# A change to a kernel

A Trainium2 kernel in Tile. Each change is traced through the code before it is run; then its result is given, and at the end why.

## The inputs

From the reference program:

~~~python
D_MODEL = 1024
BATCH = 1
SEQ = 512
DEPTH = 1
N_MEM = 256
RMS_EPS = 1e-6
GN_EPS = 1e-5
ATT_HEADS = 8
ATT_HEAD_DIM = 64
ATT_WIDTH = ATT_HEADS * ATT_HEAD_DIM
ROT_DIM = ATT_HEAD_DIM // 4
ROPE_THETA = 500000.0
DILATED_PATTERNS = ((128, 1), (512, 4), (2048, 16))
RET_HEADS = 4
RET_HEAD_DIM = 128
RET_WIDTH = RET_HEADS * RET_HEAD_DIM
RET_CHUNK = 128
RET_ROPE_THETA = 10000.0
MIX_WIDTH = ATT_WIDTH + RET_WIDTH
IN_PROJ_WIDTH = 3 * ATT_WIDTH + 4 * RET_WIDTH
XATT_HEADS = 4
XATT_HEAD_DIM = D_MODEL // XATT_HEADS
FFN_HIDDEN = -(-(8 * D_MODEL) // (3 * 256)) * 256
GRID_W = 64
CTX_LEN = 256
EPS = 1e-6
N_MOD = 6
GDN_HEADS = 8
GDN_DK = 128
GDN_DV = 128
GDN_CONV = 5
GDN_CHUNK = 64
DT_MIN = 0.001
DT_MAX = 0.1
GDN_QKV_W = GDN_HEADS * (2 * GDN_DK + GDN_DV)
MLA_HEADS = 8
MLA_Q_LORA = 384
MLA_KV_LORA = 256
MLA_NOPE = 128
MLA_ROPE = 64
MLA_V = 128
MLA_QK = MLA_NOPE + MLA_ROPE
Q_BLOCK = 128
ROPE_THETA_2 = 10000.0
ROPE_AXIS = MLA_ROPE // 2
D_FF = 4 * D_MODEL
def setup_inputs(seed=0):
    out = dict(first_inputs(seed))
    for name, value in second_inputs(seed + 1).items():
        if name != "x":
            out[name + "_2"] = value
    return out
def setup_inputs(seed=0):
    import zlib
    import numpy as np
    out = dict(_drawn_inputs(seed))
    spreads = {}
    factors = {'ret_gn_g': 2.725,
     'ctx_2': 5.697,
     'b_mod_2': 7.742,
     'norm_attn_2': 8.0,
     'norm_mlp_2': 8.0,
     'gdn_out_norm_2': 8.0,
     'mla_q_a_norm_2': 8.0,
     'mla_kv_a_norm_2': 8.0,
     'w_uq_2': 2.993,
     'q_norm_2': 8.0,
     'k_norm_2': 8.0}
    for name, (base, spread) in spreads.items():
        noise = np.random.default_rng([zlib.crc32(name.encode()), seed]).standard_normal(out[name].shape)
        drawn = base * np.exp(spread * noise) if base else spread * noise
        out[name] = jnp.asarray(drawn.astype(out[name].dtype))
    for name, factor in factors.items():
        out[name] = (out[name] * factor).astype(out[name].dtype)
    return out
~~~

## The kernel

This version passes the check below. Parts that the changes do not touch are left out, as marked.

~~~python
import math
from contextlib import ExitStack
import numpy as np
import concourse.bass as bass
import concourse.tile as tile
from concourse import mybir
F32 = mybir.dt.float32
F32R = mybir.dt.float32r
BF = mybir.dt.bfloat16
AF = mybir.ActivationFunctionType
OP = mybir.AluOpType
AX = mybir.AxisListType
PSUM = bass.MemoryType.PSUM
P = 128
D = 1024
T = 512
NEG = -1.0e30
PHASE_A = dict(a=((4, 18), (2, 14)))
PHASE_B = dict(a=((3, 15), (2, 8)), w=((3, 4), (2, 7), (1.5, 4), (1, 3)))
PHASE_C = dict(a=((6, 6), (4, 4), (3, 3), (2, 3)), t=((3, 3), (2, 8)))
PHASE_D = dict(a=((4, 21), (2, 20)))
BANKS_A = dict(pt=2, sc=3, fl=1)
BANKS_B = dict(pt=2, sc=4)
BANKS_C = dict(pt=1, sc=3, pa=2)
# ... lines 25 to 28 left out
    def tab(rot, theta):
        inv = np.float32(theta) ** (-(np.arange(0, rot, 2, dtype=np.float32) / np.float32(rot)))
        ang = (pos[:, None] * inv[None, :].astype(np.float32)).astype(np.float64)
        return np.cos(ang).astype(np.float32), np.sin(ang).astype(np.float32)
    def tok(a):
        return np.ascontiguousarray(a.reshape(4, 128, -1).transpose(1, 0, 2))
# ... lines 35 to 63 left out
class Kernel:
    def __init__(self, ctx, tc, ap):
        self.ctx, self.tc, self.nc, self.ap = ctx, tc, tc.nc, ap
        e = ctx.enter_context
        self.const = e(tc.tile_pool(name="const", bufs=1))
        self.wp = e(tc.tile_pool(name="wp", bufs=2))
        self.xt = e(tc.tile_pool(name="xt", bufs=1))
        self.tmp = e(tc.tile_pool(name="tmp", bufs=2))
        self.fill_stack = ExitStack()
        self.fill = self.fill_stack.enter_context(tc.tile_pool(name="fill", bufs=1, side="right"))
        self.xs_stack = ExitStack()
        self.xs = self.xs_stack.enter_context(tc.tile_pool(name="xs", bufs=1))
        self.dram = e(tc.tile_pool(name="dram", bufs=1, space=bass.MemoryType.DRAM))
        self.pg = e(tc.tile_pool(name="pgp", bufs=2, space=PSUM))
# ... lines 78 to 80 left out
        self.mhalf = self.const.tile([128, 8], F32, name="mhalf")
        self.nc.gpsimd.memset(self.mhalf, -0.5)
    def psum(self, **banks):
        if getattr(self, "ps", None) is not None:
            self.ps_stack.close()
        self.ps_stack = ExitStack()
        self.ps = self.ps_stack.enter_context(self.tc.tile_pool(name="ps", bufs=1, space=PSUM, reuse_waits="tile"))
        self.banks = banks
    def bank(self, shape, tag):
        if tag == "pg":
            return self.pg.tile(shape, F32, name=tag)
        return self.ps.tile(shape, F32, name=tag, bufs=self.banks[tag])
    def phase(self, **sizes):
        if getattr(self, "pages", None) is not None:
            self.phase_stack.close()
        self.phase_stack = ExitStack()
        self.pages = None
        if sizes:
            self.pages = self.phase_stack.enter_context(self.tc.tile_pool(name="pages", bufs=1, reuse_waits="tile"))
        self.sizes = {k: sorted(v) for k, v in sizes.items()}
    def page(self, shape, dtype=F32, s="a"):
        n = 4 * math.prod(shape)
        for kib, bufs in self.sizes[s]:
            if n <= kib * 1024:
                tag = f"{s}{int(kib * 1024)}"
                return self.pages.tile([128] + list(shape), dtype, name=tag, tag=tag, bufs=bufs)
        raise ValueError(n)
    def load_const(self, name, shape, page=False):
        t = self.page(shape[1:]) if page else self.const.tile(shape, F32, name=name)
        self.nc.sync.dma_start(t, self.ap[name])
        return t
    def brow(self, src, n=D):
        t = self.page([n])
        a = bass.AP(tensor=src.tensor, offset=src.offset, ap=[[0, 128], [1, n]])
        self.nc.sync.dma_start(t, a)
        return t
    def split(self, hi, lo, src, scale=None):
        nc = self.nc
        if scale is None:
            nc.scalar.activation(hi, src, AF.Copy)
            nc.vector.tensor_tensor(lo, src, hi.bitcast(F32), op=OP.subtract)
        else:
            nc.scalar.activation(hi, src, AF.Copy, scale=scale)
            nc.vector.scalar_tensor_tensor(lo, src, scale, hi.bitcast(F32), op0=OP.mult, op1=OP.subtract)
    def weights(self, w, k0, kt, f0, fn, again=0):
# ... lines 126 to 128 left out
        for g in range(0, kt, kg):
            n = min(kg, kt - g)
            r0 = (k0 + g) * 128
            raw = self.wp.tile([128, n, fn], F32, name="wraw", bufs=2)
# ... lines 133 to 136 left out
            hi = self.wp.tile([128, n, fn], F32R, name="whi", bufs=2)
            lo = self.wp.tile([128, n, fn], F32R, name="wlo", bufs=2)
# ... lines 139 to 142 left out
    def mm3(self, out, a, b, start, stop):
        mm = self.nc.tensor.matmul
        mm(out, a[0], b[0], start=start, stop=False)
        mm(out, a[0], b[1], start=False, stop=False)
        mm(out, a[1], b[0], start=False, stop=stop)
    def rstd(self, ss, n, eps, tag="rstd"):
        g = self.nc.gpsimd
        w = ss.shape[1]
        t = self.tmp.tile([128, w], F32, name=tag + "m")
        g.tensor_scalar(t, ss, 1.0 / n, eps, op0=OP.mult, op1=OP.add)
        r = self.tmp.tile([128, w], F32, name=tag)
        g.tensor_tensor(r, t, self.mhalf[:, :w], op=OP.pow)
        return r
    def sumsq(self, src, tag="ss"):
        junk = self.tmp.tile([128, D], BF, name="junk", bufs=1)[:, :src.shape[-1]]
        ss = self.tmp.tile([128, 1], F32, name=tag)
        self.nc.scalar.activation(junk, src, AF.Square, accum_out=ss)
        return ss
    def xT_tiles(self, nk=8, n=T):
        hi = self.xt.tile([128, nk, n], F32R, name="xhi")
        lo = self.xt.tile([128, nk, n], F32R, name="xlo")
        return hi, lo
    def norm_T(self, xt, t, XT, gB):
        nc = self.nc
        r = self.rstd(self.sumsq(xt), D, 1e-6)
        xn = self.page([D])
        nc.vector.scalar_tensor_tensor(xn, xt, r, gB, op0=OP.mult, op1=OP.mult)
        for g in range(2):
            pt = self.bank([128, 4, 128], "pt")
            for k in range(4):
                nc.tensor.transpose(pt[:, k], xn[:, (4 * g + k) * 128:(4 * g + k + 1) * 128], self.ident)
            s = (slice(None), slice(4 * g, 4 * g + 4), slice(t * 128, t * 128 + 128))
            self.split(XT[0][s], XT[1][s], pt)
    def pre(self, g):
        gB = self.brow(g)
        XT = self.xT_tiles()
        for t in range(4):
            self.norm_T(self.x[t], t, XT, gB)
        return self.by_k(XT)
    def proj_tok(self, X, w, f0, nt=4, fn=256, W=None):
        kt = len(X)
        W = W or self.weights(w, 0, kt, f0, fn)
        for t2 in range(nt // 2):
            ps = self.bank([128, 2, fn], "pg")
            for i in range(2):
                t = 2 * t2 + i
                for k in range(kt):
                    a = [v[:, t * 128:t * 128 + 128] for v in X[k]]
                    self.mm3(ps[:, i], a, W[k], k == 0, k == kt - 1)
            yield t2, ps
    def proj_feat(self, X, w, f0, nf=2, n=T):
        kt = len(X)
        W = self.weights(w, 0, kt, f0, nf * 128)
        for f in range(nf):
            ps = self.bank([128, n], "pg")
            for k in range(kt):
                a = [v[:, f * 128:f * 128 + 128] for v in W[k]]
                self.mm3(ps, a, X[k], k == 0, k == kt - 1)
            yield f, ps
    def out_proj(self, YT, w, k0, sink):
        kt = len(YT)
        for c in range(4):
            ps = [self.bank([128, 256], ("sc", "pg")[t % 2]) for t in range(4)]
            W = []
            for g in range(0, kt, 4):
# ... lines 208 to 214 left out
                W = []
            for t in range(4):
                sink(c, t, ps[t])
    def post(self, g, add=None):
# ... lines 219 to 221 left out
        ss = [self.tmp.tile([128, 4], F32, name=f"yss{t}", bufs=1) for t in range(4)]
        def take(c, t, p):
            cs = slice(c * 256, c * 256 + 256)
            junk = self.tmp.tile([128, 256], BF, name="yjunk", bufs=1)
            if add is None:
                nc.scalar.activation(junk, p, AF.Square, accum_out=ss[t][:, c:c + 1])
                nc.vector.tensor_tensor(y[t][:, cs], p, gB[:, cs], op=OP.mult)
            else:
                a = add[t][:, cs]
                nc.vector.tensor_tensor(a, p, a, op=OP.add)
                nc.scalar.activation(junk, a, AF.Square, accum_out=ss[t][:, c:c + 1])
                nc.gpsimd.tensor_tensor(a, a, gB[:, cs], op=OP.mult)
        def end():
            for t in range(4):
                s1 = self.tmp.tile([128, 1], F32, name="yss")
                nc.vector.tensor_reduce(s1, ss[t], AX.X, OP.add)
                r = self.rstd(s1, D, 1e-6)
                nc.vector.scalar_tensor_tensor(self.x[t], y[t], r, self.x[t], op0=OP.mult, op1=OP.add)
        return take, end
    @staticmethod
    def by_k(XT):
        return [[v[:, k] for v in XT] for k in range(8)]
    def rope(self, v, tab, hn, half):
        nc = self.nc
        n = 2 * half
        for t0 in (0, 2):
            a, b = self.page([2, hn, n]), self.page([2, hn, n])
            vt = v[:, t0:t0 + 2]
            def tb(i, j):
                return tab[:, t0:t0 + 2, None, i:j].to_broadcast([128, 2, hn, j - i])
            nc.vector.tensor_tensor(a, vt[..., :n], tb(0, n), op=OP.mult)
            nc.vector.tensor_tensor(b[..., :half], vt[..., half:n], tb(n, n + half), op=OP.mult)
            nc.vector.tensor_tensor(b[..., half:], vt[..., :half], tb(n + half, 2 * n), op=OP.mult)
            nc.vector.tensor_tensor(vt[..., :n], a, b, op=OP.add)
    def to_feat(self, v, c0):
        pt = self.bank([128, 4, 128], "pt")
        for t in range(4):
            self.nc.tensor.transpose(pt[:, t], v[:, t, c0:c0 + 128], self.ident)
        r = self.page([512], F32R), self.page([512], F32R)
        self.split(r[0], r[1], pt.rearrange("p a b -> p (a b)"))
        return r
    def mixer(self):
        nc, ap = self.nc, self.ap
        XT = self.pre(ap["pre_mix_g"])
# ... lines 266 to 269 left out
        cnt = self.load_const("cnt", [128, 512], True)
        def proj(f0, func=AF.Copy):
            t = self.page([4, 256])
            for t2, ps in self.proj_tok(XT, w, f0):
                nc.scalar.activation(t[:, 2 * t2:2 * t2 + 2], ps, func)
            return t
        rg = [proj(3072 + c * 256, AF.Silu) for c in range(2)]
        def dilated(q, k, v, h0):
            for h in range(4):
# ... lines 279 to 283 left out
                den = self.tmp.tile([128, 4], F32, name="aden")
                for i in range(4):
# ... lines 286 to 290 left out
                    mx = self.tmp.tile([128, 1], F32, name="amx")
                    nc.vector.tensor_tensor_reduce(pr[:, :n], sc[:, :n], cmask[:, c0:], 1.0, NEG, OP.add, OP.max, accum_out=mx)
                    nm = self.tmp.tile([128, 1], F32, name="anm")
# ... lines 294 to 303 left out
                rd = self.tmp.tile([128, 4], F32, name="ard")
                nc.vector.reciprocal(rd, den)
                sq = self.page([4, 64])
                ss = self.tmp.tile([128, 4], F32, name="ass")
# ... lines 308 to 315 left out
        def retention(q, k, v, c):
            for hh in range(2):
# ... lines 318 to 334 left out
                mv = self.tmp.tile([128, 4, 2], F32, name="rmv")
                for t in range(4):
                    bs = self.tmp.tile([128, 6], F32, name="rbs")
                    nc.vector.bn_stats(bs, po[:, t])
                    nc.vector.bn_aggr(mv[:, t], bs)
                va = self.tmp.tile([128, 4], F32, name="rva")
                nc.gpsimd.tensor_scalar(va, mv[:, :, 1], 1e-5, None, op0=OP.add)
                r = self.tmp.tile([128, 4], F32, name="rr")
# ... lines 343 to 359 left out
        YT = self.xT_tiles()
# ... lines 361 to 368 left out
    def memory(self):
        nc, ap = self.nc, self.ap
        gB = self.brow(ap["mem_norm_g"])
        MT = [self.page([4, 256], F32R) for _ in range(4)]
# ... lines 373 to 382 left out
        M = [[MT[k // 4 * 2 + i][:, k % 4] for i in range(2)] for k in range(8)]
        w = ap["w_kv_mem"][0]
        K, V = [], []
        for h in range(4):
            W = self.weights(w, 0, 8, h * 256, 256)
# ... lines 388 to 394 left out
        for h in range(4):
            W = self.weights(w, 0, 8, D + h * 256, 256)
# ... lines 397 to 404 left out
    def cross(self):
        nc, ap = self.nc, self.ap
        K, V = self.memory()
        XT = self.pre(ap["pre_mem_g"])
        OT = []
        def queries(h):
            q = [self.page([2, 512], F32R) for _ in range(2)]
            for f, ps in self.proj_feat(XT, ap["w_q_mem"][0], h * 256):
                self.split(q[0][:, f], q[1][:, f], ps)
            return q
        def attend(h, q):
            pT = [self.page([2, 512], F32R) for _ in range(2)]
            pts = [self.bank([128, 4, 128], "pt") for _ in range(2)]
            for t2 in range(2):
# ... lines 419 to 423 left out
                mx = self.tmp.tile([128, 2], F32, name="xmx")
                nc.vector.tensor_reduce(mx, sc, AX.X, OP.max)
                nm = self.tmp.tile([128, 2], F32, name="xnm")
                nc.vector.tensor_scalar(nm, mx, -1.0 / 16, None, op0=OP.mult)
                p = self.page([2, 256])
                l = self.tmp.tile([128, 2], F32, name="xl")
                for i in range(2):
                    nc.scalar.activation(p[:, i], sc[:, i], AF.Exp, bias=nm[:, i:i + 1], scale=1.0 / 16, accum_out=l[:, i:i + 1])
                rl = self.tmp.tile([128, 2], F32, name="xrl")
# ... lines 433 to 455 left out
    def swiglu(self):
        nc, ap = self.nc, self.ap
        XT = self.pre(ap["pre_ffn_g"])
        w, wd = ap["w_gate_up"][0], ap["w_down"][0]
        y = [self.page([D]) for _ in range(4)]
        def hidden(f0, nf):
            out, sg = [], []
            for f, ps in self.proj_feat(XT, w, f0 * 128, nf):
                g = self.page([512])
                nc.scalar.activation(g, ps, AF.Silu)
                sg.append(g)
            for f, ps in self.proj_feat(XT, w, 2816 + f0 * 128, nf):
                nc.vector.tensor_tensor(sg[f], sg[f], ps, op=OP.mult)
                h = self.page([2, 512], F32R)
                self.split(h[:, 0], h[:, 1], sg[f])
                out.append([h[:, 0], h[:, 1]])
            return out
        def keep(c, t, p):
            nc.scalar.activation(y[t][:, c * 256:c * 256 + 256], p, AF.Copy)
        H = []
# ... lines 476 to 479 left out
        H = []
# ... lines 481 to 485 left out
    def dbg(self, name, t):
        if name in self.ap:
            self.nc.sync.dma_start(self.ap[name], t)
    def rows_T(self, srcs, tag, func=None, eng=None, pool=None):
        nc = self.nc
        n = sum(k for _, k in srcs)
        r = (pool or self.tmp).tile([128, 128], F32, name="rows" + (tag if pool else "r"), bufs=1)[:n]
# ... lines 493 to 501 left out
    def cols(self, srcs, tag, pool=None, eng=None):
        pt = self.rows_T(srcs, tag, None, eng, pool)
        c = (pool or self.const).tile([128, pt.shape[1]], F32, name=tag)
        self.nc.vector.tensor_copy(c, pt)
        return c
    def modulation_inputs(self):
        nc, ap = self.nc, self.ap
        pt = self.rows_T([(ap["c_2"], 8), (ap["c_ctx_2"], 8)], "crow", AF.Silu, nc.scalar, self.fill)
        cs = self.fill.tile([128, 8, 32], F32, name="cs")
        nc.gpsimd.memset(cs, 0.0)
        nc.vector.tensor_copy(cs[:, :, :2], pt.rearrange("p (v k) -> p k v", v=2))
        bm = self.cols([(ap["b_mod_2"], 48)], "bmod", self.fill, nc.scalar)
        self.mod_in = cs, bm
    def modulation(self):
        nc, ap = self.nc, self.ap
        cs, bm = self.mod_in
        mods = self.mods = self.const.tile([128, 48, 2], F32, name="mods")
        w = ap["w_mod_2"][0]
        self.modrow = {}
        for j in range(6):
            ps = self.bank([128, 256], "fl")
            for k in range(8):
                raw = self.fill.tile([128, 1024], F32, name="fraw", bufs=3)
# ... lines 525 to 527 left out
            m = self.fill.tile([128, 256], F32, name="fm")
# ... lines 529 to 536 left out
            if j in (2, 5):
                pr = self.bank([8, 128], "fl")
                nc.tensor.transpose(pr, mods[:, 8 * j:8 * j + 8, 0], self.ident)
                r = self.fill.tile([8, 128], F32, name="fr")
                nc.vector.tensor_copy(r, pr)
                d = self.modrow[j] = self.dram.tile([8, 128], F32, name=f"modrow{j}")
                nc.scalar.dma_start(d, r)
    def gain_shift(self, g, sh, sc, v, tag):
        a = self.const.tile([128, 8], F32, name=tag)
        self.nc.vector.scalar_tensor_tensor(a, self.mods[:, sc * 8:sc * 8 + 8, v], 1.0, g, op0=OP.add, op1=OP.mult)
        return a, self.mods[:, sh * 8:sh * 8 + 8, v]
# ... lines 548 to 567 left out
    def prepare(self):
# ... lines 569 to 572 left out
        self.hc = self.hc_stack.enter_context(self.tc.tile_pool(name="hc", bufs=1, side="right", reuse_waits="tile"))
        def cols(srcs, tag):
            return self.cols([(ap[nm], n) for nm, n in srcs], tag, None, nc.scalar)
# ... lines 576 to 579 left out
        HC = [self.hc.tile([128, 4, 256], F32R, name="hc", tag=f"hc{i}") for i in range(4)]
# ... lines 581 to 593 left out
        self.sel = con.tile([64, 16], F32R, name="sel16")
        s0 = self.tmp.tile([64, 16], F32, name="sel0", bufs=1)
        nc.scalar.dma_start(s0, ap["sel16"])
        nc.scalar.activation(self.sel, s0, AF.Copy)
        self.ones = con.tile([128, 1], F32, name="ones")
        nc.gpsimd.memset(self.ones, 1.0)
        self.idb = con.tile([128, 128], BF, name="idb")
# ... lines 601 to 603 left out
        self.msk = con.tile([128, 2, 128], BF, name="gmask")
        nc.vector.tensor_scalar(self.msk, tri[:, :2], -1.0, -NEG, op0=OP.add, op1=OP.mult)
    def second(self):
# ... lines 607 to 610 left out
        HC = self.HC
        XT = self.xT_tiles()
        xd = self.dram.tile([T, D], F32, name="xd")
        self.store_x(xd)
        self.mod_T(self.x, *self.gsx, lambda k: [XT[i][:, k] for i in range(2)])
        H = self.by_k(XT)
# ... lines 617 to 619 left out
        self.hb = self.hb_stack.enter_context(self.tc.tile_pool(name="hb", bufs=1, side="right", reuse_waits="tile"))
# ... lines 621 to 623 left out
        GD = self.dram.tile([8, 128, 512], F32, name="gd")
        def gates(j, take):
            for f in range(4):
                for i, ps in self.proj_feat(H, w, 4832 + 1024 * j + f * 256):
                    p = self.page([512])
                    nc.scalar.activation(p, ps, AF.Sigmoid)
                    take(2 * f + i, p)
        def tail():
            self.latent = self.mla_latent(H, HC, w)
            gates(0, lambda i, p: nc.scalar.dma_start(GD[i], p))
        OD = self.gdn(H, HC, w, tail)
# ... lines 635 to 637 left out
        MD = self.mla(*self.latent)
        SM = {}
# ... lines 640 to 645 left out
        def branch(src, wb, gate):
            X = []
# ... lines 648 to 660 left out
        def gate0(i):
            p = self.page([512])
            nc.sync.dma_start(p, GD[i])
            return p
        A = branch(OD, "w_branch_gdn_2", gate0)
        B = branch(MD, "w_branch_mla_2", SM.__getitem__)
        Y = []
# ... lines 668 to 673 left out
        def residual(m):
            mB = self.brow(self.modrow[m])
            def sink(c, t, ps):
                cs = slice(c * 256, c * 256 + 256)
                u = self.page([256])
                nc.vector.tensor_tensor(u, ps, mB[:, cs], op=OP.mult)
                nc.gpsimd.tensor_tensor(self.x[t][:, cs], self.x[t][:, cs], u, op=OP.add)
            return sink
        self.out_proj(Y, ap["w_out_2"][0], 0, residual(2))
        XT = self.xT_tiles()
        self.mod_T(self.x, *self.gsm, lambda k: [XT[i][:, k] for i in range(2)])
        H = self.by_k(XT)
        sink = residual(5)
        k0 = 0
        for n in (12, 12, 8):
            R = []
# ... lines 690 to 699 left out
    def rope2(self, v, tab, n):
        nc = self.nc
        a, b = self.page([n, 64]), self.page([n, 64])
        v4, b4 = (x.rearrange("p t (s h i) -> p t s h i", s=2, h=2) for x in (v, b))
        si = tab[:, :, 64:].rearrange("p t (s h i) -> p t s h i", s=2, h=2)
        nc.vector.tensor_tensor(a, v, tab[:, :, :64], op=OP.mult)
        for h in range(2):
            nc.vector.tensor_tensor(b4[:, :, :, h], v4[:, :, :, 1 - h], si[:, :, :, h], op=OP.mult)
        nc.vector.tensor_tensor(v, a, b, op=OP.add)
    def mla_latent(self, H, HC, w):
# ... lines 710 to 713 left out
        rot = con.tile([128, 64], F32, name="rotg")
        nm = ap["k_norm_2"]
        nc.sync.dma_start(rot, bass.AP(tensor=nm.tensor, offset=nm.offset + 128, ap=[[0, 128], [1, 64]]))
        ropx = con.tile([128, 4, 128], F32, name="ropx")
        nc.sync.dma_start(ropx, ap["ropx"])
        Z = [self.page([704]) for _ in range(6)]
        for f0, fn in ((0, 256), (256, 256), (512, 192)):
            W = self.weights(w, 0, 8, 4128 + f0, fn)
# ... lines 722 to 725 left out
        kr = con.tile([128, 6, 64], F32, name="kr")
        ssr = con.tile([128, 6], F32, name="ssr")
        CQ = [con.tile([128, 2, 512], F32R, name="cq", tag=f"inv{k}") for k in range(3)]
        CKV = [[self.hc.tile([128, 768], F32R, name="ckv", tag=f"hc{2 * k + i}") for i in range(2)] for k in range(2)]
        for t in range(6):
# ... lines 731 to 736 left out
            junk = self.tmp.tile([128, D], BF, name="junk", bufs=1)
# ... lines 738 to 752 left out
        ropq = con.tile([128, 512], F32, name="ropq", tag="ropx")
        nc.scalar.dma_start(ropq, ap["ropq"])
        gq = con.tile([128, 1], F32, name="gq")
# ... lines 756 to 760 left out
    def mla(self, CQ, CKV, kr, ssr, ropq):
        nc, ap = self.nc, self.ap
        act, dve, mm = nc.scalar.activation, nc.vector, nc.tensor.matmul
        gq, gk = self.gains
        MD = self.dram.tile([8, 128, 512], F32, name="md")
# ... lines 766 to 770 left out
        KR = self.page([2, 768], F32R)
# ... lines 772 to 777 left out
        def roots(parts, n, extra, eps, tag):
            pq = self.bank([128, n], "pt")
            for t in range(n):
                for i, v in enumerate(parts):
                    d = v.shape[0]
                    mm(pq[:, t:t + 1], v[:, t * 128:t * 128 + 128], self.ones[:d], start=i == 0, stop=i == len(parts) - 1)
            ss = self.tmp.tile([128, n], F32, name=tag + "s")
            if extra is None:
                dve.tensor_copy(ss, pq)
            else:
                dve.tensor_tensor(ss, pq, extra, op=OP.add)
            return self.rstd(ss, *eps, tag)
        VP, WP = {}, {}
        def inputs(h):
            if h % 2 == 0:
                WP[0] = self.weights(ap["w_ukv_2"][0], 0, 2, h * 256, 512)
            W = self.weights(ap["w_uq_2"][0], 0, 3, h * 192, 256, 64)
# ... lines 795 to 797 left out
            QN = self.page([2, 512], F32R)
# ... lines 799 to 808 left out
            QR = self.page([2, 512], F32R)
            self.split(QR[:, 0], QR[:, 1], f)
            rq = roots([sqn, sqr[:64]], 4, None, (1, 192e-6), "mq")
            nrq = self.tmp.tile([128, 4], F32, name="mnq")
            nc.gpsimd.tensor_scalar(nrq, rq, -1.0, None, op0=OP.mult)
            KT = self.page([2, 768], F32R)
# ... lines 815 to 843 left out
        def attend(h, QN, QR, rq, nrq, KT, rkB):
            V = VP.pop(h)
            o = self.page([512], s="t")
            for t2 in range(2):
                p2 = []
                for i in range(2):
                    t = 2 * t2 + i
                    ts = slice(t * 128, t * 128 + 128)
                    m2 = self.tmp.tile([128, 2], F32, name="mm2", bufs=4)
# ... lines 853 to 859 left out
                    nm = self.tmp.tile([128, 1], F32, name="mnm", bufs=4)
                    dve.scalar_tensor_tensor(nm, m2[:, 0:1], m2[:, 1:2], nrq[:, t:t + 1], op0=OP.max, op1=OP.mult)
                    l = self.tmp.tile([128, 1], F32, name="ml2", bufs=4)
                    act(p, p, AF.Exp, bias=nm, scale=rq[:, t:t + 1], accum_out=l)
                    rl = self.tmp.tile([128, 1], F32, name="mrl", bufs=4)
# ... lines 865 to 867 left out
                PT = []
# ... lines 869 to 886 left out
    def gdn_gates(self, H, HC, w):
        nc, ap = self.nc, self.ap
        W = self.weights(w, 0, 8, 4096, 32)
        lg = self.page([768])
        for X, n, o in ((HC, 256, 0), (H, 512, 256)):
# ... lines 892 to 898 left out
        par = self.tmp.tile([128, 2, 16], F32, name="gpar", bufs=1)
        for i, nm in enumerate(("gdn_dt_bias_2", "gdn_a_log_2")):
            nc.sync.dma_start(par[:, i], bass.AP(tensor=ap[nm].tensor, offset=ap[nm].offset, ap=[[0, 128], [1, 16]]))
        C = [128, 6, 16]
        def bc(a):
            return a[:, None, :].to_broadcast(C)
        def new(n):
            return self.const.tile(C, F32, name=n)
        g = {n: new("g_" + n) for n in ("nb", "egc", "negc", "gl", "bd")}
        x, y, lb = (self.tmp.tile(C, F32, name=n, bufs=1) for n in ("gx", "gy", "gb"))
        nc.vector.tensor_copy(x, pt[:, :, :16])
        nc.vector.scalar_tensor_tensor(y, x, -1.0, x, op0=OP.mult, op1=OP.max)
        nc.scalar.activation(y, y, AF.Exp, scale=-1.0)
        nc.scalar.activation(y, y, AF.Ln, bias=1.0)
        nc.vector.scalar_tensor_tensor(lb, x, 0.0, y, op0=OP.min, op1=OP.subtract)
        nc.vector.tensor_tensor(x, pt[:, :, 16:], bc(par[:, 0]), op=OP.add)
        nc.vector.scalar_tensor_tensor(y, x, -1.0, x, op0=OP.mult, op1=OP.max)
        nc.scalar.activation(y, y, AF.Exp, scale=-1.0)
        nc.scalar.activation(y, y, AF.Ln, bias=1.0)
        nc.vector.scalar_tensor_tensor(x, x, 0.0, y, op0=OP.max, op1=OP.add)
# ... lines 919 to 926 left out
        gp = self.page([6, 64])
        nc.gpsimd.memset(gp, 0.0)
        for d in range(2):
            sl = slice(8 * d, 8 * d + 8)
            nc.vector.tensor_copy(gp[:, :, 8 * d:8 * d + 8], pc[:, d])
            nc.vector.tensor_copy(gp[:, :, 32 + 8 * d:40 + 8 * d], pc[:, d])
# ... lines 933 to 939 left out
        rg = self.const.tile([64, 768], F32R, name="rg")
        for a, n in ((0, 4), (4, 2)):
# ... lines 942 to 944 left out
            pr = pr.rearrange("p a b -> p (a b)")
            c = slice(a * 128, (a + n) * 128)
            nc.scalar.activation(rg[:, c], pr, AF.Copy)
            nc.vector.tensor_tensor(rg[32:, c], pr[32:], rg[32:, c].bitcast(F32), op=OP.subtract)
        g["rows"] = rg
        return g
    def gdn(self, H, HC, w, tail):
        nc, ap = self.nc, self.ap
        mm, act, dve = nc.tensor.matmul, nc.scalar.activation, nc.vector
        con = self.const
        sel, cw, onw, ones, idb, msk = self.sel, self.convw, self.onw, self.ones, self.idb, self.msk
        X, L, Y = (self.hb.tile([128, 32, 32], F32, name="inv", tag=f"inv{k}") for k in range(3))
        tm = [con.tile([128, 136], F32, name=f"invt{v}") for v in range(2)]
        nc.gpsimd.memset(X, 0.0)
        def conv(ps, tile):
            raw, acc = (self.page([sum(p.shape[1] for p in ps)]) for _ in range(2))
            o = 0
            for p in reversed(ps):
                n = p.shape[1]
                act(raw[:, o:o + n], p, AF.Copy)
                act(acc[:, o:o + n], p, AF.Copy, scale=cw[:, 48 + tile:49 + tile])
                for i in (0, 1, 3, 4):
                    wi = cw[:, 24 * i + tile:24 * i + tile + 1]
# ... lines 968 to 971 left out
                o += n
            act(acc, acc, AF.Silu)
            return acc, raw
        def product(W, X, f, n, tag):
            ps = self.bank([128, n], tag)
            for k in range(8):
                self.mm3(ps, [v[:, f * 128:f * 128 + 128] for v in W[k]], X[k], k == 0, k == 7)
            return ps
        def ahead(f0):
            W = self.weights(w, 0, 8, f0, 256)
            return W, [product(W, HC, f, 256, "sc") for f in range(2)]
        def feat(f0, both, first=None):
            W, pc = first or (None, None)
            W = W or self.weights(w, 0, 8, f0, 256)
            for f in range(2):
                r = [product(W, H, f, 512, "pg")]
                if both:
                    r.append(pc[f] if pc else product(W, HC, f, 256, "pg"))
                yield r
        def turn(src, dst, n=6):
            for a, m in ((0, min(n, 4)), (4, n - 4)):
                if m > 0:
                    pt = self.bank([128, m, 128], "pt")
                    for t in range(m):
                        nc.tensor.transpose(pt[:, t], src[:, (a + t) * 128:(a + t) * 128 + 128], self.ident)
                    act(dst[:, a:a + m], pt, AF.Copy)
        OD = self.dram.tile([8, 128, 512], F32, name="od")
        def inputs(pair):
# ... lines 1000 to 1007 left out
            for c, raw in kc:
                kt = self.page([6, 128])
                turn(c, kt)
                ss = self.tmp.tile([128, 6], F32, name="kss")
                for t in range(6):
                    act(raw[:, t * 128:t * 128 + 128], kt[:, t], AF.Square, accum_out=ss[:, t:t + 1])
                r.append(self.rstd(ss, 1, 1e-6, "krs"))
                ktok.append(kt)
# ... lines 1016 to 1022 left out
            for q, sq in qc:
                qT.append(q)
                act(sq, q, AF.Square)
                pq = self.bank([128, 4], "pt")
                for t in range(4):
                    mm(pq[:, t:t + 1], sq[:, t * 128:t * 128 + 128], ones, start=True, stop=True)
                s1 = self.tmp.tile([128, 4], F32, name="qss")
                dve.tensor_copy(s1, pq)
# ... lines 1031 to 1036 left out
        def states(pair, qT, sq_, kT, ktok, vtok):
            h0 = 2 * pair
            E, M = {}, {}
            for h in range(2):
                pg = [self.bank([128, n, 128], "sc") for n in (2, 4)]
                pk = self.bank([128, 4, 128], "sc")
                for c in range(6):
                    k = kT[h][:, c]
                    mm(pg[c >= 2][:, c - 2 * (c >= 2)], k, k, start=True, stop=True)
                    if c >= 2:
                        mm(pk[:, c - 2], k, qT[h][:, (c - 2) * 128:(c - 1) * 128], start=True, stop=True)
                for d in range(2):
                    i = d * 8 + h0 + h
                    ec, e = self.page([2, 128], s="w"), self.page([4, 128], s="w")
                    for a, n in ((0, 2), (2, 4)):
                        pe = self.bank([128, n, 128], "sc" if a else "pt")
                        pf = pe.rearrange("p a b -> p (a b)")
                        mm(pf, sel[:, i:i + 1].to_broadcast([64, 128]), g["rows"][:, a * 128:(a + n) * 128], start=True, stop=False)
                        mm(pe, idb, msk[:, d, None, :].to_broadcast([128, n, 128]), start=False, stop=True)
                        for c in range(n):
                            act((e if a else ec)[:, c], pe[:, c], AF.Exp, bias=g["nb"][:, a + c, i:i + 1])
                    m = self.page([6, 128], s="w")
                    dve.tensor_tensor(m[:, :2], ec, pg[0], op=OP.mult)
                    dve.tensor_tensor(m[:, 2:], e, pg[1], op=OP.mult)
                    dve.tensor_tensor(e, e, pk, op=OP.mult)
                    for b in range(4):
                        q = 32 * (2 * d + b // 2)
                        act(X[q:q + 32, 12 * h + b % 2:12 * h + 12:2], m[32 * b:32 * b + 32, :, 32 * b:32 * b + 32], AF.Copy)
                    E[h, d], M[h, d] = e, m
            dve.transpose(L[:64], X[:64].rearrange("p n i -> p i n"))
            dve.transpose(L[64:].rearrange("p a b -> p b a"), X[64:].rearrange("p n i -> p i n"))
            nc.gpsimd.memset(Y, 0.0)
            nc.gpsimd.memset(Y.rearrange("p a b -> p (a b)")[:, ::33], 1.0)
            for j in range(31):
                n = 31 - j
                vs = [(v, (j + 2 - v) // 2, slice(v, j + 1, 2)) for v in range(min(2, j + 1))]
                for v, w, b in vs:
                    t_ = tm[v][:, :n * w].rearrange("p (a b) -> p a b", a=n)
                    dve.tensor_tensor(t_, L[:, j + 1:, j:j + 1].to_broadcast([128, n, w]), Y[:, j:j + 1, b].to_broadcast([128, n, w]), op=OP.mult)
                for v, w, b in vs:
                    t_ = tm[v][:, :n * w].rearrange("p (a b) -> p a b", a=n)
                    dve.tensor_tensor(Y[:, j + 1:, b], Y[:, j + 1:, b], t_, op=OP.subtract)
            R1, R2 = X, L
            dve.transpose(R1.rearrange("p n b -> p b n"), Y.rearrange("p a b -> p b a"))
            dve.transpose(R2.rearrange("p n a -> p a n"), Y)
            def blk(b):
                return slice(32 * b, 32 * b + 32)
            D2 = range(2)
            pairs = [[(2 * p + d, 2 * p + 1 - d) for p in D2] for d in D2]
            h1 = [slice(64 * d, 64 * d + 64) for d in D2]
            h2 = h1[::-1]
            for h in D2:
                m, TT = [M[h, d] for d in D2], [self.page([6, 64], s="w") for d in D2]
                for d in D2:
                    Rt, Ru = (R1, R2) if d == 0 else (R2, R1)
                    def diag(R, b):
                        q = 32 * (2 * d + b // 2)
                        return R[q:q + 32, 12 * h + b % 2:12 * h + 12:2]
                    for b in range(4):
                        act(m[d][blk(b), :, blk(b)], diag(Ru, b), AF.Copy)
                    for b in ((0, 1, 2), (3, 2, 1))[d]:
                        act(TT[d][blk(b), :, blk(b % 2)], diag(Rt, b), AF.Copy)
                    z = (0, 1) if d == 0 else (3, 0)
                    act(TT[d][blk(z[0]), :, blk(z[1])], diag(Rt, z[0]), AF.Copy, scale=0.0)
                pa, P = [self.bank([128, 6, 32], "sc") for d in D2], [self.page([6, 32], s="w") for d in D2]
                for c in range(6):
                    for p in D2:
                        for d in D2:
                            b1, b2 = pairs[d][p]
                            mm(pa[d][blk(b2), c], m[d][blk(b1), c, blk(b2)], TT[d][blk(b1), c, blk(b1 % 2)], start=True, stop=True)
                for d in D2:
                    for b1, b2 in pairs[d]:
                        dve.tensor_copy(P[d][blk(b2)], pa[d][blk(b2)])
                pb = [self.bank([128, 6, 64], "sc") for d in D2]
                for c in range(6):
                    for d in D2:
                        b1, b2 = pairs[d][d]
                        mm(pb[d][blk(b2), c, 32:], m[d][blk(b2), c, blk(b2)], P[d][blk(b2), c], start=True, stop=True)
                for c in range(6):
                    for p in D2:
                        for d in D2:
                            b1, b2 = pairs[d][p]
                            mm(pb[d][blk(b1), c, :32], P[d][blk(b2), c], m[d][blk(b2), c, blk(b2)], start=True, stop=True)
                for d in D2:
                    b1, b2 = pairs[d][d]
                    dve.tensor_scalar(TT[d][blk(b2), :, blk(b1 % 2)], pb[d][blk(b2), :, 32:], -1.0, None, op0=OP.mult)
                    for b1, b2 in pairs[d]:
                        act(m[d][blk(b1), :, blk(b2)], pb[d][blk(b1), :, :32], AF.Copy, scale=-1.0)
                pa, P = [self.bank([128, 6, 64], "sc") for d in D2], [self.page([6, 64], s="w") for d in D2]
                for c in range(6):
                    for d in D2:
                        mm(pa[d][h2[d], c], m[d][h1[d], c, h2[d]], TT[d][h1[d], c], start=True, stop=True)
                for d in D2:
                    dve.tensor_copy(P[d][h2[d]], pa[d][h2[d]])
                pb = [self.bank([128, 6, 64], "sc") for d in D2]
                for c in range(6):
                    for d in D2:
                        mm(pb[d][h1[d], c], P[d][h2[d], c], m[d][h2[d], c, h2[d]], start=True, stop=True)
                for d in D2:
                    act(m[d][h1[d], :, h2[d]], pb[d][h1[d]], AF.Copy, scale=-1.0)
            S = self.page([4, 128], s="w")
            O = [self.page([4, 128], s="w") for h in range(2)]
            for s in range(6):
                st = []
                for h in range(2):
                    cs = (s, (1, 0, 5, 4, 3, 2)[s])
                    st.append([(d, cs[d], d * 8 + h0 + h, S[:, 2 * h + d]) for d in range(2)])
                kv = [self.bank([128, 2, 2, 128], "sc") for h in range(2)]
                po = [None, None]
                r, vd, vn, u = ({} for _ in range(4))
                for h in range(2):
                    for d, c, i, St in st[h]:
                        if s:
                            mm(kv[h][:, d, 0], kT[h][:, c], St, start=True, stop=True)
                        if s >= 2:
                            mm(kv[h][:, d, 1], qT[h][:, (c - 2) * 128:(c - 1) * 128], St, start=True, stop=True)
                for h in range(2):
                    for d, c, i, St in st[h]:
                        r[h, d] = vtok[h][:, c]
                        if s:
                            r[h, d] = self.hb.tile([128, 128], F32, name="gr", bufs=4)
                            dve.scalar_tensor_tensor(r[h, d], kv[h][:, d, 0], g["negc"][:, c, i:i + 1], vtok[h][:, c], op0=OP.mult, op1=OP.add)
                        if s >= 2:
                            u[h, d] = self.hb.tile([128, 128], F32, name="gou", bufs=4)
                            act(u[h, d], kv[h][:, d, 1], AF.Copy, scale=g["egc"][:, c, i:i + 1])
                for h in range(2):
                    for d, c, i, St in st[h]:
                        mm(kv[h][:, d, 0], M[h, d][:, c], r[h, d], start=True, stop=True)
                for h in range(2):
                    for d, c, i, St in st[h]:
                        if s < 5:
                            vd[h, d] = self.hb.tile([128, 128], F32, name="gvd", bufs=4)
                            dve.tensor_scalar(vd[h, d], kv[h][:, d, 0], g["bd"][:, c, i:i + 1], None, op0=OP.mult)
                        if s >= 2:
                            vn[h, d] = self.hb.tile([128, 128], F32, name="gvn", bufs=4)
                            act(vn[h, d], kv[h][:, d, 0], AF.Copy)
                for h in range(2):
                    po[h] = self.bank([128, 2, 2, 128], "sc")
                    for d, c, i, St in st[h]:
                        if s < 5:
                            mm(po[h][:, d, 1], ktok[h][:, c], vd[h, d], start=True, stop=True)
                    for d, c, i, St in st[h]:
                        if s >= 2:
                            mm(po[h][:, d, 0], E[h, d][:, c - 2], vn[h, d], start=True, stop=True)
                for h in range(2):
                    for d, c, i, St in st[h]:
# ... lines 1183 to 1186 left out
                    for d, c, i, St in st[h]:
                        if s >= 2:
                            o = O[h][:, c - 2]
                            if s >= 4:
                                nc.gpsimd.tensor_tensor(o, o, u[h, d], op=OP.add)
                                dve.tensor_tensor(o, o, po[h][:, d, 0], op=OP.add)
                            else:
                                dve.tensor_tensor(o, u[h, d], po[h][:, d, 0], op=OP.add)
            return O
        def output(pair, O, sq_):
            h0 = 2 * pair
            zp = []
            for ps, in feat(3072 + pair * 256, False):
                z = self.page([512])
                act(z, ps, AF.Silu)
                zp.append(z)
            for h in range(2):
                o = O[h]
                t4 = [self.tmp.tile([128, 4], F32, name=f"on{j}") for j in range(3)]
                for t in range(4):
                    junk = self.tmp.tile([128, D], BF, name="junk", bufs=1)[:, :128]
                    act(junk, o[:, t], AF.Square, accum_out=t4[0][:, t:t + 1])
                dve.tensor_tensor(t4[1], sq_[h], sq_[h], op=OP.mult)
                dve.tensor_tensor(t4[1], t4[1], t4[0], op=OP.mult)
# ... lines 1211 to 1222 left out
        for pair in range(4):
            O = states(pair, *inp)
            sq_ = inp[1]
            if pair < 3:
                inp = inputs(pair + 1)
            else:
                tail()
            output(pair, O, sq_)
        return OD
    def load_x(self, src, pages=True):
        self.x = [self.page([D]) if pages else self.xs.tile([128, D], F32, name=f"x{t}") for t in range(4)]
        for t in range(4):
            self.nc.sync.dma_start(self.x[t], src[t * 128:t * 128 + 128])
    def store_x(self, dst):
        for t in range(4):
            self.nc.scalar.dma_start(dst[t * 128:t * 128 + 128], self.x[t])
def build(ctx, tc, ap, stages=("mixer",)):
    ctx.enter_context(tc.manual_schedule(engines={mybir.EngineType.SP}))
    K = Kernel(ctx, tc, ap)
# ... lines 1242 to 1251 left out
_INS = [
# ... lines 1253 to 1258 left out
_STAGES = ("mixer", "cross", "swiglu", "second")
def kernel(**inputs):
# ... lines 1261 to 1268 left out
    for name, a in arrays.items():
        ap[name.split("_", 1)[1]] = nc.dram_tensor(name, a.shape, mybir.dt.from_np(a.dtype), kind="ExternalInput").ap()
    ap["out"] = nc.dram_tensor("out_0_dram", (1, T, D), F32, kind="ExternalOutput").ap()
# ... lines 1272 to 1276 left out
~~~

## The check

Each version is built for the chip and then run in the instruction-level simulator with its race detector on. The run must end, and the outputs must be finite and agree with the reference within bounds. A version can fail by a data race, a semaphore race, a deadlock, NaN or inf, wrong values, a read of memory that it has not written, or a refusal by the build. The simulator fills memory that was never written with NaN and refuses most reads of bytes that still belong to an earlier tile. Tile gives a tile its slot at its first write; tiles of one tag take their slots in the order in which the code first writes them, while other ready work may be reordered; a deadlock over slots is found when the kernel is built.

## Change 1, to the kernel above

~~~diff
--- before.py
+++ after.py
@@ -1036,6 +1036,10 @@
             return qT, sq_, kT, ktok, vtok
         def states(pair, qT, sq_, kT, ktok, vtok):
             h0 = 2 * pair
+            D2 = range(2)
+            lane = {(h, d): slice(12 * h + 6 * d, 12 * h + 6 * d + 6) for h in D2 for d in D2}
+            def blk(b):
+                return slice(32 * b, 32 * b + 32)
             E, M = {}, {}
             for h in range(2):
                 pg = [self.bank([128, n, 128], "sc") for n in (2, 4)]
@@ -1060,11 +1064,13 @@
                     dve.tensor_tensor(m[:, 2:], e, pg[1], op=OP.mult)
                     dve.tensor_tensor(e, e, pk, op=OP.mult)
                     for b in range(4):
-                        q = 32 * (2 * d + b // 2)
-                        act(X[q:q + 32, 12 * h + b % 2:12 * h + 12:2], m[32 * b:32 * b + 32, :, 32 * b:32 * b + 32], AF.Copy)
+                        xb, mb = X[blk(b), lane[h, d]], m[blk(b), :, blk(b)]
+                        if d == 0:
+                            act(xb, mb, AF.Copy)
+                        else:
+                            dve.transpose(xb, mb)
                     E[h, d], M[h, d] = e, m
-            dve.transpose(L[:64], X[:64].rearrange("p n i -> p i n"))
-            dve.transpose(L[64:].rearrange("p a b -> p b a"), X[64:].rearrange("p n i -> p i n"))
+            dve.transpose(L, X.rearrange("p n i -> p i n"))
             nc.gpsimd.memset(Y, 0.0)
             nc.gpsimd.memset(Y.rearrange("p a b -> p (a b)")[:, ::33], 1.0)
             for j in range(31):
@@ -1079,61 +1085,58 @@
             R1, R2 = X, L
             dve.transpose(R1.rearrange("p n b -> p b n"), Y.rearrange("p a b -> p b a"))
             dve.transpose(R2.rearrange("p n a -> p a n"), Y)
-            def blk(b):
-                return slice(32 * b, 32 * b + 32)
-            D2 = range(2)
             pairs = [[(2 * p + d, 2 * p + 1 - d) for p in D2] for d in D2]
             h1 = [slice(64 * d, 64 * d + 64) for d in D2]
             h2 = h1[::-1]
+            V, TT, pa, P, pb = ([None, None] for _ in range(5))
             for h in D2:
-                m, TT = [M[h, d] for d in D2], [self.page([6, 64], s="w") for d in D2]
-                for d in D2:
-                    Rt, Ru = (R1, R2) if d == 0 else (R2, R1)
-                    def diag(R, b):
-                        q = 32 * (2 * d + b // 2)
-                        return R[q:q + 32, 12 * h + b % 2:12 * h + 12:2]
-                    for b in range(4):
-                        act(m[d][blk(b), :, blk(b)], diag(Ru, b), AF.Copy)
-                    for b in ((0, 1, 2), (3, 2, 1))[d]:
-                        act(TT[d][blk(b), :, blk(b % 2)], diag(Rt, b), AF.Copy)
-                    z = (0, 1) if d == 0 else (3, 0)
-                    act(TT[d][blk(z[0]), :, blk(z[1])], diag(Rt, z[0]), AF.Copy, scale=0.0)
-                pa, P = [self.bank([128, 6, 32], "sc") for d in D2], [self.page([6, 32], s="w") for d in D2]
+                V[h] = [[R[:, lane[h, d]] for R in ((R1, R2), (R2, R1))[d]] for d in D2]
+                pa[h] = self.bank([128, 6, 32], "sc")
                 for c in range(6):
                     for p in D2:
                         for d in D2:
                             b1, b2 = pairs[d][p]
-                            mm(pa[d][blk(b2), c], m[d][blk(b1), c, blk(b2)], TT[d][blk(b1), c, blk(b1 % 2)], start=True, stop=True)
+                            mm(pa[h][blk(b2), c], M[h, d][blk(b1), c, blk(b2)], V[h][d][0][blk(b1), c], start=True, stop=True)
+                P[h] = self.page([6, 32], s="w")
+                dve.tensor_copy(P[h], pa[h])
+            for h in D2:
+                TT[h] = self.page([6, 64], s="w")
                 for d in D2:
-                    for b1, b2 in pairs[d]:
-                        dve.tensor_copy(P[d][blk(b2)], pa[d][blk(b2)])
-                pb = [self.bank([128, 6, 64], "sc") for d in D2]
+                    b1, b2 = pairs[d][d]
+                    nc.gpsimd.memset(TT[h][blk(b1), :, blk(b2 % 2)], 0.0)
+                    for b in (b1, b2):
+                        nc.gpsimd.tensor_copy(TT[h][blk(b), :, blk(b % 2)], V[h][d][0][blk(b)])
+                    for b in range(4):
+                        act(M[h, d][blk(b), :, blk(b)], V[h][d][1][blk(b)], AF.Copy)
+                pb[h] = self.bank([128, 6, 64], "sc")
                 for c in range(6):
                     for d in D2:
                         b1, b2 = pairs[d][d]
-                        mm(pb[d][blk(b2), c, 32:], m[d][blk(b2), c, blk(b2)], P[d][blk(b2), c], start=True, stop=True)
+                        mm(pb[h][blk(b2), c, 32:], V[h][d][1][blk(b2), c], P[h][blk(b2), c], start=True, stop=True)
                 for c in range(6):
                     for p in D2:
                         for d in D2:
                             b1, b2 = pairs[d][p]
-                            mm(pb[d][blk(b1), c, :32], P[d][blk(b2), c], m[d][blk(b2), c, blk(b2)], start=True, stop=True)
+                            mm(pb[h][blk(b1), c, :32], P[h][blk(b2), c], V[h][d][1][blk(b2), c], start=True, stop=True)
                 for d in D2:
                     b1, b2 = pairs[d][d]
-                    dve.tensor_scalar(TT[d][blk(b2), :, blk(b1 % 2)], pb[d][blk(b2), :, 32:], -1.0, None, op0=OP.mult)
+                    dve.tensor_scalar(TT[h][blk(b2), :, blk(b1 % 2)], pb[h][blk(b2), :, 32:], -1.0, None, op0=OP.mult)
                     for b1, b2 in pairs[d]:
-                        act(m[d][blk(b1), :, blk(b2)], pb[d][blk(b1), :, :32], AF.Copy, scale=-1.0)
-                pa, P = [self.bank([128, 6, 64], "sc") for d in D2], [self.page([6, 64], s="w") for d in D2]
+                        act(M[h, d][blk(b1), :, blk(b2)], pb[h][blk(b1), :, :32], AF.Copy, scale=-1.0)
+            for h in D2:
+                pa[h] = self.bank([128, 6, 64], "sc")
                 for c in range(6):
                     for d in D2:
-                        mm(pa[d][h2[d], c], m[d][h1[d], c, h2[d]], TT[d][h1[d], c], start=True, stop=True)
-                for d in D2:
-                    dve.tensor_copy(P[d][h2[d]], pa[d][h2[d]])
-                pb = [self.bank([128, 6, 64], "sc") for d in D2]
+                        mm(pa[h][h2[d], c], M[h, d][h1[d], c, h2[d]], TT[h][h1[d], c], start=True, stop=True)
+                P[h] = self.page([6, 64], s="w")
+                dve.tensor_copy(P[h], pa[h])
+            for h in D2:
+                pb[h] = self.bank([128, 6, 64], "sc")
                 for c in range(6):
                     for d in D2:
-                        mm(pb[d][h1[d], c], P[d][h2[d], c], m[d][h2[d], c, h2[d]], start=True, stop=True)
+                        mm(pb[h][h1[d], c], P[h][h2[d], c], M[h, d][h2[d], c, h2[d]], start=True, stop=True)
                 for d in D2:
-                    act(m[d][h1[d], :, h2[d]], pb[d][h1[d]], AF.Copy, scale=-1.0)
+                    act(M[h, d][h1[d], :, h2[d]], pb[h][h1[d]], AF.Copy, scale=-1.0)
             S = self.page([4, 128], s="w")
             O = [self.page([4, 128], s="w") for h in range(2)]
             for s in range(6):
~~~

### Trace

1. The hunks, in order.
   - Hunk 1: `D2` and `blk` move to the top of `states`, and `lane` is new there. `lane[h, d]` is six lanes starting at 12h + 6d.
   - Hunk 2: the X fill uses quadrant b. For d = 1 it uses `dve.transpose(xb, mb)` instead of an ACT copy. One `dve.transpose(L, ...)` replaces two.
   - Hunk 3: V holds views of R1/R2. pa, P, pb and TT are indexed by h instead of d, so both directions share one "sc" bank and one "w" page. TT is filled on gpsimd. The h loop is split into stages.

2. Names. `blk`, `D2` and `lane` are set before first use. `V, TT, pa, P, pb = ([None, None] for _ in range(5))` makes five separate lists. Every entry is set in an h loop before it is read.

3. X coverage. h = 0, d = 0 takes lanes 0..5 and h = 1, d = 1 takes lanes 18..23, in all four quadrants. Are lanes 24..31 written? On the first pair they come from `nc.gpsimd.memset(X, 0.0)`. On later pairs they come from R1, since `R1, R2 = X, L` and the transpose fills every lane. There R1 holds an identity, and the recurrence reads only `L[:, j + 1:, j:j + 1]`, which is below the diagonal. These lanes are finite and harmless.

4. Orientation for d = 1. Formerly the output view `p b a` gave L[lane, a, b] = m[a, b]. Now the block transpose gives X[n, lane, i] = m[i, n], and the common transpose gives L[lane, i, n] = X[n, lane, i] = m[i, n]. The two agree. For d = 0, L[lane, i, n] = m[n, i], as before. The Trainium skill's VectorE page says the DVE transposes independent 32×32 blocks, and each view here has an inner run of 32 in one quadrant.

5. Views back. R1[a, lane, b] = Y[a, b], and R2 is its transpose. V[h][d][0] is R1 for d = 0 and R2 for d = 1, the old Rt; V[h][d][1] is the old Ru. Quadrant b holds block b, so `V[h][d][0][blk(b1), c]` starts on the same partition as `M[h, d][blk(b1), c, blk(b2)]`. The operands match.

6. Pages. [6, 32] is 768 bytes, so it falls in the 1 KiB tag with three slots, of which P[0] and P[1] take two. [6, 64] is 1536 bytes, in the 1.5 KiB tag with four slots: TT[0], TT[1], and the two later P pages. The `ec` pages sharing the 1 KiB tag have been read before P is first written. No slot is awaited by something that precedes its release.

7. TT coverage. For d = 0 the pair is (0, 1): the memset covers block 0 columns 32..63, copies cover blocks 0 and 1 on the diagonal, and `dve.tensor_scalar` covers block 1 columns 0..31. For d = 1 the pair is (3, 2): block 3 columns 0..31, diagonals 3 and 2, block 2 columns 32..63. All 128 partitions by 64 columns are written before the `TT[h][h1[d], c]` reads. GpSimd touches only SBUF here.

8. First pa. pairs[0] is (0,1), (2,3) and pairs[1] is (1,0), (3,2). Writes run from row tile 0 to quadrant 1, row 1 to quadrant 0, row 2 to quadrant 3, and row 3 to quadrant 2. Each quadrant has one writer row tile, and all 128 partitions are filled before `dve.tensor_copy(P[h], pa[h])`. No element goes unwritten.

9. First pb. Does any quadrant of the shared bank now receive two row tiles?
   - `mm(pb[h][blk(b2), c, 32:], V[h][d][1][blk(b2), c], P[h][blk(b2), c], ...)` has the row tile equal to b2: d = 0 is row 1 into quadrant 1, d = 1 is row 2 into quadrant 2. This holds for c = 0 through 5.
   - `mm(pb[h][blk(b1), c, :32], P[h][blk(b2), c], V[h][d][1][blk(b2), c], ...)` runs row 1 into quadrant 0, row 0 into quadrant 1, row 3 into quadrant 2, row 2 into quadrant 3.
   - Quadrant 1 therefore receives rows 1 and 0; quadrant 2 receives rows 2 and 3, all in one bank.

10. The old code on the same count. pb[0] had row 1 to quadrant 1, then row 1 to quadrant 0 and row 3 to quadrant 2. pb[1] had row 2 to quadrant 2, then row 0 to quadrant 1 and row 2 to quadrant 3. No bank × quadrant had two row tiles. Merging d into one bank creates the sharing.

11. What orders those writes? At the junction the queue holds: c = 5 row 1 to quadrant 1, c = 5 row 2 to quadrant 2, c = 0 row 1 to quadrant 0, row 0 to quadrant 1, row 3 to quadrant 2. All are on TensorE, with no semaphore among them. The Trainium skill's TensorE page says matmuls in distinct row groups run concurrently, starting about 4 ns apart, though they end in program order. Its PSUM page says two TensorE writes from different row tiles of one tiling mode into one bank × quadrant raise a collision, and that software must keep them apart. Disjoint columns (`32:` against `:32`) do not help, since the rule goes by bank × quadrant. No printed line separates the two groups, so the suspicion stands.

12. Written-bits in that bank. Every matmul has `start=True` and nothing accumulates, so a clear of another group's bits loses no sum.

13. Readers of pb. `dve.tensor_scalar` and `act` read the one bank in turn; Tile serializes two engines on one bank. All cells they read were written: columns 32.. in quadrants 1 and 2, columns ..32 in all four.

14. Last two products. pa takes rows 0..63 to partitions 64..127 and the reverse. pb takes rows 64..127 to partitions 0..63 and the reverse. Each quadrant has one 64-row tile. `dve.tensor_copy(P[h], pa[h])` reads a fully written tile. These close.

15. Weighing. The algebra, the coverage and the slots hold. The one open fault is the pb bank: rows 1 and 0 in quadrant 1, rows 2 and 3 in quadrant 2, ordered only by the TensorE queue. It lies on the first pair's path and comes before any output is compared. It depends on the check holding two row tiles to that rule. The forecast is a PSUM conflict in `pb[h]`; a pass remains possible if queue order is accepted there.

Verdict before the run: it fails with a data race (chance of passing: 42 in 100).

### Result

The version failed with a data race.

~~~text
PsumBankConflict: PSUM bank conflict (core 0): PE WRITE(sc_10033) and the earlier PE WRITE(sc_10033) both use PSUM bank 7, partitions 32-63, and nothing orders them: the earlier instruction is PE instruction #6435 and engine PE is only synchronized with PE instructions through #6401. PSUM collision: two Tensor Engine matmuls from different row tiles (stationary operands at SBUF partitions 32 and 0, tiling mode 32x32) write the same PSUM bank quadrant (partitions 32-63 and 32-63) without ordering. The PE array runs different row tiles of one tiling mode concurrently; on trn2 this is NRT error 1004 (PSUM_COLLISION) at 4 or more fp32 columns per matmul and silently wrong sums at 1-2 columns.
Prior Instruction I-10044 :  PE Matmult out=[dt.float32@sc_10033_set+12640:[[384, 32], [1, 32]]] in=[dt.float32@w1024_9989_set+6304:[[192, 32], [1, 32]], dt.float32@inv_9101_set+32928:[[1024, 32], [1, 32]]] start_tensor_calc=True stop_tensor_calc=True tile_size=(32, 32) tile_position=(32, 32) 
Current Instruction I-10047 :  PE Matmult out=[dt.float32@sc_10033_set+12288:[[384, 32], [1, 32]]] in=[dt.float32@inv_9100_set+192:[[1024, 32], [1, 32]], dt.float32@w1024_9989_set:[[192, 32], [1, 32]]] start_tensor_calc=True stop_tensor_calc=True tile_size=(32, 32) tile_position=(0, 32) 
~~~

## Trying a fix

Steps 9 to 11 found this fault. In the message, I-10044 is the `32:` product, row tile 32, and I-10047 the `:32` product, row tile 0; both write `pb[h]`, bank 7, partitions 32-63. The two groups need separate banks.

~~~diff
--- before.py
+++ after.py
@@ -1109,19 +1109,20 @@
                     for b in range(4):
                         act(M[h, d][blk(b), :, blk(b)], V[h][d][1][blk(b)], AF.Copy)
-                pb[h] = self.bank([128, 6, 64], "sc")
+                px = self.bank([128, 6, 32], "sc")
                 for c in range(6):
                     for d in D2:
                         b1, b2 = pairs[d][d]
-                        mm(pb[h][blk(b2), c, 32:], V[h][d][1][blk(b2), c], P[h][blk(b2), c], start=True, stop=True)
+                        mm(px[blk(b2), c], V[h][d][1][blk(b2), c], P[h][blk(b2), c], start=True, stop=True)
+                pb[h] = self.bank([128, 6, 32], "sc")
                 for c in range(6):
                     for p in D2:
                         for d in D2:
                             b1, b2 = pairs[d][p]
-                            mm(pb[h][blk(b1), c, :32], P[h][blk(b2), c], V[h][d][1][blk(b2), c], start=True, stop=True)
+                            mm(pb[h][blk(b1), c], P[h][blk(b2), c], V[h][d][1][blk(b2), c], start=True, stop=True)
                 for d in D2:
                     b1, b2 = pairs[d][d]
-                    dve.tensor_scalar(TT[h][blk(b2), :, blk(b1 % 2)], pb[h][blk(b2), :, 32:], -1.0, None, op0=OP.mult)
+                    dve.tensor_scalar(TT[h][blk(b2), :, blk(b1 % 2)], px[blk(b2)], -1.0, None, op0=OP.mult)
                     for b1, b2 in pairs[d]:
-                        act(M[h, d][blk(b1), :, blk(b2)], pb[h][blk(b1), :, :32], AF.Copy, scale=-1.0)
+                        act(M[h, d][blk(b1), :, blk(b2)], pb[h][blk(b1)], AF.Copy, scale=-1.0)
             for h in D2:
                 pa[h] = self.bank([128, 6, 64], "sc")
~~~

`px` receives only row 1 in quadrant 1 and row 2 in quadrant 2; `pb[h]` receives one row tile per quadrant. The risk is two more "sc" tiles per pair over four slots: `px` and `pb` of h = 1 reuse the slots of `pa[0]` and `pa[1]`, whose copies to `P` already come first in the code, so no wait cycle arises. A later fault hidden by the first remains possible, but the other products keep one row tile per quadrant. Chance of passing: 87 in 100.

The patched version passed the check.

The run confirms that the build finds no wait cycle over the "sc" slots, and the check finds no second fault; the patched version was not run on a chip. The four slots named before the run are those of `BANKS_B`; the line that selects it for this stage is left out of the printed code. The patch cures the fault: it adds no wait between the two groups but gives each its own bank, which also parts rows 2 and 3 in quadrant 2. It gives up a bank saving: this stage again takes two "sc" tiles per head, though both directions still share each. No other printed product needs mending.

## Why change 1 failed

The PSUM page of the Trainium skill gives the rule: two TensorE writes from different row tiles of one tiling mode may not meet unordered in one bank × quadrant, even at disjoint columns. Before the change, one bank per direction protected these lines. A chip is exposed as well: the page reports error 1004 at 4 or more columns, and these matmuls write 32.

The trace in hindsight. Steps 9 to 11 decided it, and they hold. The run settles the doubt in step 15, whether queue order is accepted: in the simulator it is not. The message names only quadrant 1; the matching conflict in quadrant 2 (rows 2 and 3) follows from the code but was never reported, and the patched version removes both.

To carry over. When tiled matmul outputs are merged into one PSUM bank, list for every 32-partition quadrant the row tiles that write it across all groups sharing the bank; writes from two different ones of one tiling mode, ordered by nothing but the TensorE queue, can collide, even at disjoint columns.
